# Transformer block: FFN, SSD and attention mixer, cross-attention, FFN

A Trainium2 kernel in Tile, and a series of changes to it. Each change is traced through the code, then its result is given.

The kernel keeps the 1024-token activations transposed, as eight 128-row tiles per 512-token half, each stored as an F32R high part and low part, and projections stream weight tiles and accumulate in PSUM tag "mm". `run` goes through the first feed-forward stage, `ssd`, `attention`, `mix_out`, `xattn` and the last feed-forward stage. In `ssd`, decay sums per head are formed by a matmul against `tri`, turned into `row` and `col` factors by the `sel` columns, and multiplied in `early` to give `seg`, from which the decay matrix L is taken and joined with the masked product `cbm`. TensorE matmuls are chained in program order by manual dependencies, Python generators are interleaved by `merge` on a modelled clock, and Tile orders the other work mainly through tile reads, writes and slots.

## The inputs

The reference program's inputs, by name, type and shape:

~~~text
x: float32 [1, 1024, 1024]
mem: float32 [1, 256, 1024]
ffn1_pre_g: float32 [1, 1024]
ffn1_w_gu: float32 [1, 1024, 5632]
ffn1_w_down: float32 [1, 2816, 1024]
ffn1_post_g: float32 [1, 1024]
mix_pre_g: float32 [1, 1024]
w_in: float32 [1, 1024, 5648]
conv_w: float32 [1, 4, 1536]
conv_b: float32 [1, 1536]
dt_bias: float32 [1, 16]
a_log: float32 [1, 16]
d_skip: float32 [1, 16]
ssd_norm_g: float32 [1, 1024]
attn_norm_g: float32 [1, 1024]
w_out: float32 [1, 2048, 1024]
mix_post_g: float32 [1, 1024]
xa_pre_g: float32 [1, 1024]
mem_g: float32 [1, 1024]
xa_wq: float32 [1, 1024, 1024]
xa_wkv: float32 [1, 1024, 2048]
xa_wo: float32 [1, 1024, 1024]
xa_post_g: float32 [1, 1024]
ffn2_pre_g: float32 [1, 1024]
ffn2_w_gu: float32 [1, 1024, 5632]
ffn2_w_down: float32 [1, 2816, 1024]
ffn2_post_g: float32 [1, 1024]
~~~

## The kernel

This version passes the check below. Parts that the changes do not touch are left out, as marked.

~~~python
from contextlib import ExitStack, contextmanager
import numpy as np
import concourse.bacc as bacc
import concourse.bass as bass
import concourse.tile as tile
from concourse import mybir
from concourse.bass_utils import run_bass_kernel_spmd
F32 = mybir.dt.float32
F32R = mybir.dt.float32r
BF16 = mybir.dt.bfloat16
AF = mybir.ActivationFunctionType
ALU = mybir.AluOpType
AX = mybir.AxisListType
PSUM = bass.MemoryType.PSUM
P = 128
S = 1024
H = 512
KT = 8
D_MODEL = 1024
NFF = 22
MEM = 256
EPS = 1e-6
BIG = 131072.0
PARAMS = [
    ("ffn1_pre_g", 8), ("ffn1_post_g", 8), ("mix_pre_g", 8), ("mix_post_g", 8),
    ("xa_pre_g", 8), ("mem_g", 8), ("xa_post_g", 8), ("ffn2_pre_g", 8), ("ffn2_post_g", 8),
    ("attn_norm_g", 8), ("ssd_norm_g", 8), ("conv_w", 48), ("conv_b", 12), ("d_skip", 8),
    ("dt_bias", 16), ("a_log", 16), ("sel", 10),
]
PCOL = {}
_c = 0
for _n, _w in PARAMS:
    PCOL[_n] = (_c, _w)
    _c += _w
NPAR = _c
CONST_N = 128 * 5
NOSYNC = mybir.DependencyInfo(mybir.DependencyClass.NoSync, mybir.DependencyReason.DATA)
class Kern:
    def __init__(self, nc, tc, ap):
        self.nc, self.tc, self.ap = nc, tc, ap
        self.uid = 0
        self.clock = 0.0
        self.prev = None
        self.floating = None
        self.pins = []
        self.later = []
        self.inlater = False
    def nm(self, base):
        self.uid += 1
        return f"{base}_{self.uid}"
    def t(self, pool, shape, dt, tag, bufs=None):
        kw = {} if bufs is None else {"bufs": bufs}
        return pool.tile(shape, dt, tag=tag, name=self.nm(tag), **kw)
    @contextmanager
    def pools(self, tag, left, right):
        with ExitStack() as st:
            def pool(n, **kw):
                return st.enter_context(
                    self.tc.tile_pool(name=self.nm(tag + n), bufs=1, reuse_waits="tile", **kw)
                )
            yield [pool(n) for n in left] + [pool(n, side="right") for n in right] + [pool("ps", space=PSUM)]
    def par(self, name, i=0, n=1):
        c, _ = PCOL[name]
        return self.params[:, c + i : c + i + n]
    def _after(self, ins, prev):
        self.tc.add_manual_dep(ins, prev.name, NOSYNC, reason="order on TensorE")
# ... lines 67 to 82 left out
    def kp(self, inst):
        if self.inlater:
            self.tc.keep_in_program_order(inst)
    def run_later(self, upto):
# ... lines 87 to 90 left out
        self.inlater = False
    def mm(self, out, lhsT, rhs, start, stop):
        n = 1
        for d in out.shape[1:]:
            n *= d
        dt = rhs.dtype
        cost = n * 0.422 * (4 if dt == F32 else 1)
        if dt == F32R and n < 256:
            cost = 213.0
        self._pe(self.nc.tensor.matmul(out, lhsT, rhs, start=start, stop=stop), cost)
    def tr(self, out, src, ident=None):
        self._pe(self.nc.tensor.transpose(out, src, self.ident if ident is None else ident), 109.0)
    @contextmanager
# ... lines 104 to 110 left out
    def run_all(gen):
        for _ in gen:
            pass
    def merge(self, a, ta, b, tb):
        ca = cb = 0.0
        live = [True, True]
        while live[0] or live[1]:
            i = 0 if live[0] and (not live[1] or ca * tb <= cb * ta) else 1
            t0 = self.clock
            try:
                next((a, b)[i])
            except StopIteration:
                live[i] = False
            d = self.clock - t0
            if i == 0:
                ca += d
            else:
                cb += d
# ... lines 129 to 140 left out
    def wstream(self, srcs, ahead=1):
        q = []
        srcs = list(srcs)
        while srcs or q:
            while srcs and len(q) <= ahead:
                q.append(self.wtile(*srcs.pop(0)))
            yield q.pop(0)
    def split(self, hi, lo, src, eng=None):
        self.kp(self.nc.scalar.copy(hi, src))
        self.kp(
            (eng or self.nc.vector).tensor_tensor(out=lo, in0=src, in1=hi.bitcast(F32), op=ALU.subtract)
        )
    def mm3(self, ps, pairs, first=True, last=True):
        n = len(pairs)
        for i, (wh, wl, xh, xl) in enumerate(pairs):
# ... lines 156 to 178 left out
    def proj_now(self, w, hh):
        g = self.proj(w, hh)
        while True:
            try:
                next(g)
            except StopIteration as e:
                return e.value
    def rms_cols(self, groups, c, ones=None, r2=None):
        nc = self.nc
        ps = self.t(self.msp, [P, H], F32, "ms", bufs=1)
        nb = 0
        for accs in groups:
            for b in range(accs[0].shape[1] // P):
                for i, acc in enumerate(accs):
                    self.mm(
                        ps[:, nb : nb + 1], acc[:, b * P : (b + 1) * P],
                        (self.ones if ones is None else ones)[: acc.shape[0], 0:1], i == 0, i == len(accs) - 1,
                    )
                nb += 1
        if r2 is not None:
            self.kp(nc.vector.tensor_tensor(out=c, in0=ps[:, 0:nb], in1=r2, op=ALU.mult))
            self.kp(nc.vector.tensor_tensor(out=c, in0=c, in1=r2, op=ALU.mult))
            self.kp(nc.scalar.activation(c, c, AF.Sqrt, bias=self.eps))
        else:
            self.kp(nc.scalar.activation(c, ps[:, 0:nb], AF.Sqrt, bias=self.eps))
        self.kp(nc.vector.reciprocal(c, c))
        if r2 is not None:
            self.kp(nc.vector.tensor_tensor(out=c, in0=c, in1=r2, op=ALU.mult))
    def rms_rows(self, c, r):
        nc = self.nc
        pool, tag = self.msp, "ms"
        nb = c.shape[1]
        dg = self.t(self.tp, [P, 4, P], F32, "dg", bufs=1)
        self.kp(
            nc.vector.tensor_tensor(
                out=dg[:, 0:nb, :], in0=self.ident[:, :].unsqueeze(1).to_broadcast([P, nb, P]),
                in1=c.unsqueeze(2).to_broadcast([P, nb, P]), op=ALU.mult,
            )
        )
        ps = self.t(pool, [P, H], F32, tag, bufs=1)
        self.mm(ps[:, 0 : nb * P], self.one, dg[:, 0:nb, :].rearrange("p a b -> p (a b)"), True, True)
        self.kp(nc.scalar.copy(r, ps[:, 0 : nb * P]))
    def sumsq(self, accs, i, src):
        nc = self.nc
        if i < 2:
            self.kp(nc.scalar.square(accs[i], src))
        else:
            sq = self.t(self.tp, [P, H], F32, f"sq{i % 2}")[:, 0 : src.shape[-1]]
            self.kp(nc.scalar.square(sq, src))
            eng = nc.gpsimd if i % 2 else nc.vector
            self.kp(eng.tensor_tensor(out=accs[i % 2], in0=accs[i % 2], in1=sq, op=ALU.add))
    def new_accs(self, n=H):
        return [self.t(self.fp, [P, H], F32, f"acc{i}")[:, 0:n] for i in range(2)]
    def xl(self, hh, dt):
        return self.t(self.xp, [P, H], dt, f"xl{hh}", bufs=KT + 1)
    def resid(self, hh, step, start=0):
        def one(d):
            XH, XL = self.XH[hh][d].bitcast(F32), self.XL[hh][d].bitcast(F32)
            self.XL[hh][d] = self.xl(hh, F32)
            self.kp(self.nc.gpsimd.tensor_tensor(out=self.XL[hh][d], in0=XH, in1=XL, op=ALU.add))
        self.later += [(self.clock + start + step * d, lambda d=d: one(d)) for d in range(KT)]
    def post(self, hh, gname, r2, out=None, step=None, cs=slice(0, H)):
        nc = self.nc
        n = cs.stop - cs.start
        nb = n // P
        accs = self.new_accs(n)
        for d in range(KT):
            self.sumsq(accs, d, self.F[hh][d][:, cs])
        c = self.t(self.tp, [P, 4], F32, "cpost", bufs=2)[:, 0:nb]
        r = self.t(self.fp, [P, H], F32, "rpost", bufs=1)[:, 0:n]
        def cols():
            self.rms_cols([accs], c, r2=None if r2 is None else r2[:, cs.start // P : cs.stop // P])
        def rows():
            self.rms_rows(c, r)
        def apply(d):
            F = self.F[hh][d][:, cs]
            self.kp(
                nc.vector.scalar_tensor_tensor(
                    out=F, in0=F, scalar=self.par(gname, d), in1=r, op0=ALU.mult, op1=ALU.mult
                )
            )
            self.kp(nc.vector.tensor_tensor(out=F, in0=F, in1=self.XL[hh][d][:, cs], op=ALU.add))
            if out is not None:
                nc.sync.dma_start(out=out[d, :, hh * H + cs.start : hh * H + cs.stop], in_=F)
                return
            self.XL[hh][d] = self.xl(hh, F32R)
            self.split(self.XH[hh][d], self.XL[hh][d], F, nc.gpsimd if d % 2 == 0 else nc.vector)
        accs2 = []
        def presum(d):
            if d == 0:
                accs2.extend(self.new_accs())
            self.sumsq(accs2, d, self.F[hh][d])
        T0 = self.clock
        if step is None:
            with self.pinned(T0 + 2500):
                cols()
            with self.pinned(T0 + 6000):
                rows()
            for d in range(KT):
                apply(d)
            if out is None:
                for d in range(KT):
                    presum(d)
                self.pre(hh, accs2, T0 + 23000, T0 + 28000)
            return
        t1, t2, t3 = (6000, 11000, 14000) if step > 4000 else (4500, 9000, 11000)
        q = [(t1, cols), (t2, rows)]
        for d in range(KT):
            t = t3 + step * d
            q.append((t, lambda d=d: apply(d)))
            if out is None:
                q.append((t + 800, lambda d=d: presum(d)))
        if out is None:
            c2 = self.t(self.rp, [P, 4], F32, f"cpre{hh}", bufs=2)
            r2_ = self.t(self.rp, [P, H], F32, f"rpre{hh}", bufs=1)
            q.append((t + t1 + 4000, lambda: self.rms_cols([accs2], c2)))
            q.append((t + t2 + 4000, lambda: self.rms_rows(c2[:, :], r2_)))
            self.next_norm = (r2_, c2)
        self.later += [(T0 + t, f) for t, f in q]
    def flush(self, hh):
        self.run_later(float("inf"))
        self.R[hh], self.C[hh] = self.next_norm
    def pre(self, hh, accs, t1, t2):
        c = self.t(self.rp, [P, 4], F32, f"cpre{hh}", bufs=2)
        r = self.t(self.rp, [P, H], F32, f"rpre{hh}", bufs=1)
        with self.pinned(t1):
            self.rms_cols([accs], c)
        with self.pinned(t2):
            self.rms_rows(c[:, :], r)
        self.R[hh], self.C[hh] = r, c
    def rows_of(self, c, tag, pool, bufs=1):
        r = self.t(pool, [P, c.shape[1] * P], F32, tag, bufs=bufs)
        self.rms_rows(c, r)
        return r
    def dtile(self, src):
# ... lines 314 to 319 left out
    def down(self, blocks, halves, first, cs=slice(0, H)):
        nc = self.nc
        n = cs.stop - cs.start
        for q in range(4):
# ... lines 324 to 329 left out
            for j, (i, k) in enumerate(ks):
                for d, hh, c, ps in out:
# ... lines 332 to 337 left out
                    F = self.F[hh][d][:, cs]
# ... lines 339 to 342 left out
    def new_F(self):
        self.F = [[self.t(self.fp, [P, H], F32, f"F{hh}{d}") for d in range(KT)] for hh in range(2)]
    def ffn(self, wgu, wdn, gpre, gpost, out=None, begin=None):
        nc = self.nc
        with self.pools("ff", ["a"], ["f"]) as (sp, fp, dnp):
# ... lines 348 to 350 left out
            NB = NFF // 2
# ... lines 352 to 356 left out
            def up(t, ps):
# ... lines 358 to 361 left out
                return hi, lo
            def one(f, hh, act):
                t = gate(self.proj_now(next(W), hh), hh)
                act[(f, hh)] = up(t, self.proj_now(next(W), hh))
# ... lines 366 to 375 left out
            W = [(wgu[i], g) for i in idx]
            act = {}
            if begin is None:
                W = self.wstream(W)
# ... lines 380 to 385 left out
            else:
# ... lines 387 to 396 left out
                W = self.wstream(W[3:])
# ... lines 398 to 431 left out
    def ssd(self):
        nc, ap = self.nc, self.ap
        g = self.par("mix_pre_g", 0, 8)
        with self.pools("ss", ["a"], ["b"]) as (ep, sp, pp):
            def evac(ps, u, hh):
                nc.vector.tensor_tensor(out=u[:, hh * H : (hh + 1) * H], in0=ps, in1=self.R[hh], op=ALU.mult)
            def conv(u, ti, out):
                nc.scalar.activation(
                    out, u, AF.Identity, scale=self.par("conv_w", 4 * ti + 3), bias=self.par("conv_b", ti)
                )
                for k in range(3):
                    o = out[:, 3 - k : S]
                    nc.vector.scalar_tensor_tensor(
                        out=o, in0=u[:, 0 : S - 3 + k], scalar=self.par("conv_w", 4 * ti + k), in1=o,
                        op0=ALU.mult, op1=ALU.add,
                    )
            def silu(tiles):
                for x in tiles:
                    nc.scalar.activation(x, x, AF.Silu)
# ... lines 451 to 462 left out
            def dt_weights():
# ... lines 464 to 470 left out
                return w2
            def dt_half(w2, dtT, hh):
                ps = self.t(self.mmp, [32, H], F32, "mm")
                for k in range(KT):
# ... lines 475 to 479 left out
            def dt_cols(dtT):
                pt = self.t(self.msp, [P, 8, 32], F32, "ms", bufs=1)
                for c in range(8):
                    self.tr(pt[:, c, :], dtT[:, c * P : (c + 1) * P], self.ident[0:32, 0:32])
                sb = self.t(ep, [P, 8, 32], F32, "dtw")
                nc.vector.tensor_copy(sb, pt)
                tmp = [self.t(sp, [P, 4, 8, 16], F32, f"yacc{i}") for i in range(2)]
                x, ex, u, m = (tmp[0][:, i] for i in range(4))
                ln, adt = tmp[1][:, 0], tmp[1][:, 1]
                nc.vector.tensor_tensor(out=x, in0=sb[:, :, 0:16], in1=sb[:, :, 16:32], op=ALU.add)
                nc.vector.tensor_tensor(
                    out=x, in0=x,
                    in1=self.par("dt_bias", 0, 16).unsqueeze(1).to_broadcast([P, 8, 16]), op=ALU.add,
                )
                nc.scalar.activation(ex, x, AF.Abs)
                nc.scalar.activation(ex, ex, AF.Exp, scale=-1.0)
                nc.vector.tensor_scalar(out=u, in0=ex, scalar1=1.0, scalar2=None, op0=ALU.add)
                nc.scalar.activation(ln, u, AF.Ln)
                nc.vector.tensor_scalar(out=u, in0=u, scalar1=-1.0, scalar2=None, op0=ALU.add)
                nc.vector.tensor_scalar(out=m, in0=u, scalar1=0.0, scalar2=None, op0=ALU.is_equal)
                nc.vector.tensor_tensor(out=ln, in0=ln, in1=m, op=ALU.add)
                nc.vector.tensor_tensor(out=u, in0=u, in1=m, op=ALU.add)
                nc.vector.reciprocal(u, u)
                nc.vector.tensor_tensor(out=ln, in0=ln, in1=u, op=ALU.mult)
                nc.vector.tensor_tensor(out=ln, in0=ln, in1=ex, op=ALU.mult)
                dt = self.t(sp, [P, 8, 16], F32, "dt")
                nc.vector.scalar_tensor_tensor(
                    out=dt, in0=x, scalar=0.0, in1=ln, op0=ALU.max, op1=ALU.add
                )
                a = self.t(sp, [P, 16], F32, "dta")
                nc.scalar.activation(a, self.par("a_log", 0, 16), AF.Exp)
                nc.vector.scalar_tensor_tensor(
                    out=adt, in0=dt, scalar=-1.0, in1=a[:, :].unsqueeze(1).to_broadcast([P, 8, 16]),
                    op0=ALU.mult, op1=ALU.mult,
                )
                wide = self.t(ep, [P, 8, 4, 8, 4], F32, "zs", bufs=3)
                nc.gpsimd.memset(wide, 0.0)
                for n in range(4):
                    nc.vector.tensor_copy(wide[:, :, :, n, :], adt.rearrange("p c (q h) -> p c q h", q=4))
                wide = wide.rearrange("p c q n h -> p c (q n h)")
                hi = self.t(ep, [P, 8, P], F32R, "zs", bufs=3)
                row = self.t(sp, [P, 8, P], F32R, "csr")
                col = self.t(sp, [P, 8, P], F32R, "csc")
                for b in range(2):
                    ps = self.t(self.msp, [P, 4, P], F32, "ms", bufs=1)
                    for c in range(4):
                        self.mm(ps[:, c, :], wide[:, 4 * b + c, :], self.tri, True, True)
                    self.split(hi[:, 4 * b : 4 * b + 4, :], row[:, 4 * b : 4 * b + 4, :], ps)
                for i, o in ((3, col), (0, row)):
                    nc.vector.tensor_scalar(
                        out=o, in0=row.bitcast(F32), scalar1=self.par("sel", i + 1), scalar2=self.par("sel", i + 2),
                        op0=ALU.mult, op1=ALU.add,
                    )
                    nc.vector.scalar_tensor_tensor(
                        out=o, in0=hi.bitcast(F32), scalar=self.par("sel", i), in1=o.bitcast(F32),
                        op0=ALU.mult, op1=ALU.add,
                    )
                return dt, row, col
            def bc(Bt, Ct):
                cbm = self.t(sp, [P, 8, P], F32, "cbm")
                Bl = self.t(sp, [P, 8, P], F32, "Bl")
                for c in range(8):
                    cs = slice(c * P, (c + 1) * P)
                    ps = self.t(pp, [P, 2, P], F32, "seg", bufs=2)
                    self.mm(ps[:, 0, :], Bt[:, cs], Ct[:, cs], True, True)
                    self.tr(ps[:, 1, :], Bt[:, cs])
                    nc.vector.tensor_tensor(out=cbm[:, c, :], in0=ps[:, 0, :], in1=self.tri, op=ALU.mult)
                    nc.scalar.copy(Bl[:, c, :], ps[:, 1, :])
                    yield
                return Ct, cbm, Bl
            def early(qd, c):
                hs = slice(4 * qd, 4 * qd + 4)
                xs, (Ct, cbm, Bl), (dt, row, col) = env["x", qd], env["g", qd // 2], env["dt"]
                rs = slice(32 * qd, 32 * qd + 16)
                rb = self.t(sp, [P, 4, P], F32R, "rb", bufs=2)
                nc.gpsimd.tensor_tensor(
                    out=rb[rs], in0=row[rs, c, :].bitcast(F32).unsqueeze(1).to_broadcast([16, 4, P]),
                    in1=self.par("sel", 6, 4)[rs].unsqueeze(2).to_broadcast([16, 4, P]), op=ALU.mult,
                )
                seg = self.t(pp, [P, 4, P], F32, "seg", bufs=2)
                self.mm(seg, col[rs, c, :], rb[rs], True, True)
                L = self.t(sp, [P, 4, P], F32, "L", bufs=2)
                nc.scalar.activation(L, seg, AF.Relu, scale=-1.0)
                nc.scalar.activation(L, L, AF.Exp, scale=-1.0)
                E = ed = None
                if c > 0:
                    es = self.t(pp, [P, 4, P], F32, "seg", bufs=2)
                    self.mm(es, self.onesr[32 * qd : 32 * qd + 8, :], rb[32 * qd : 32 * qd + 8], True, True)
                    E = self.t(sp, [P, 4, P], F32, "E", bufs=2)
                    ed = self.t(sp, [P, 4, 1], F32, "ed", bufs=2)
                    nc.scalar.activation(E, es, AF.Exp)
                    nc.scalar.activation(ed, es[:, :, P - 1 : P], AF.Exp)
                cs = slice(c * P, (c + 1) * P)
                xp = self.t(self.msp, [P, 256], F32, "ms", bufs=1)
                for i in range(2):
                    self.tr(xp[:, i * P : (i + 1) * P], xs[i][:, cs])
                xdt = self.t(sp, [P, 4, 64], F32, "xdt", bufs=2)
                nc.vector.tensor_tensor(
                    out=xdt, in0=xp[:, :].rearrange("p (h d) -> p h d", h=4),
                    in1=dt[:, c, hs].unsqueeze(2).to_broadcast([P, 4, 64]), op=ALU.mult,
                )
                M = self.t(sp, [P, 4, P], F32, "M", bufs=2)
                nc.vector.tensor_tensor(
                    out=M, in0=L, in1=cbm[:, c, :].unsqueeze(1).to_broadcast([P, 4, P]), op=ALU.mult
                )
                xdec = None
                if c > 0:
                    nc.vector.tensor_tensor(
                        out=E, in0=E, in1=Ct[:, cs].unsqueeze(1).to_broadcast([P, 4, P]), op=ALU.mult
                    )
                if c < 7:
                    xdec = self.t(sp, [P, 4, 64], F32, "xdec", bufs=2)
                    nc.gpsimd.tensor_tensor(
                        out=xdec, in0=xdt, in1=L[:, :, P - 1 : P].to_broadcast([P, 4, 64]), op=ALU.mult
                    )
                return ed, xdt, M, E, xdec
            def chunk(qd, c, St, ed, xdt, M, CE, xdec):
                xs, Bl = env["x", qd], env["g", qd // 2][2]
                cs = slice(c * P, (c + 1) * P)
                yp = self.t(pp, [P, 2, P], F32, "y", bufs=1)
                Sn = None
                if c < 7:
                    sps = self.t(pp, [P, 4, 64], F32, "st", bufs=1)
                    self.mm(sps, Bl[:, c, :], xdec, True, True)
                    Sn = self.t(sp, [P, 4, 64], F32, "S", bufs=2)
                    if St is None:
                        nc.vector.tensor_copy(Sn, sps)
                    else:
                        nc.gpsimd.tensor_tensor(
                            out=Sn, in0=St, in1=ed.to_broadcast([P, 4, 64]), op=ALU.mult
                        )
                        nc.vector.tensor_tensor(out=Sn, in0=Sn, in1=sps, op=ALU.add)
# ... lines 612 to 622 left out
            def chunks():
                for gr in range(2):
                    if gr:
                        env["g", gr] = yield from bc(*env["bc", gr])
                    order = [(2 * gr + n // 8, n % 8) for n in range(16)]
                    nxt = early(*order[0])
                    yield
                    for n, (qd, c) in enumerate(order):
                        cur, nxt = nxt, None
                        if n < 15:
                            nxt = early(*order[n + 1])
                            yield
                        St = chunk(qd, c, None if c == 0 else St, *cur)
                        if c == 7:
                            ready.append(qd)
                        gates()
                        yield
            ready, yacc = [], []
            def gates():
                while ready and ("z", ready[0]) in env:
                    qd = ready.pop(0)
                    if qd % 2 == 0:
                        if qd == 2:
                            group_norm(0)
                        yacc[:] = [self.t(sp, [P, H], F32, f"yacc{hh}") for hh in range(2)]
                    gate(qd)
            def gate(qd):
                xs, zs = env["x", qd], env["z", qd]
                silu(zs)
# ... lines 652 to 663 left out
            def group_norm(gr):
                c = self.norm_c[gr] = self.t(self.rp, [P, 8], F32, f"cy{gr}")
                self.rms_cols([[y] for y in yacc], c, ones=self.ones512)
# ... lines 667 to 683 left out
            def keys(n0, n1):
                mh, ml, acc, rm = env["mem"]
                if n0 == 0:
                    self.mem_c = self.t(self.rp, [P, 2], F32, "cmem")
                    self.rms_cols([[acc]], self.mem_c)
                    yield
                for n in range(n0, n1):
                    ps = yield from self.kvproj(next(W), mh, ml)
                    if n == 0:
                        self.rms_rows(self.mem_c[:, :], rm)
                    t = self.t(self.tp, [P, H], F32, "sq0")[:, 0:MEM]
                    nc.vector.tensor_tensor(out=t, in0=ps, in1=rm, op=ALU.mult)
                    i = n % 2
                    if i == 0:
                        env["ko"] = self.t(sp, [P, 4, MEM], F32R, "Bt")
                    o = env["ko"]
                    self.split(o[:, i, :], o[:, 2 + i, :], t)
                    if i == 1:
                        for j in range(2):
                            nc.gpsimd.dma_start(out=self.kv_d[n // 2][j], in_=o[:, 2 * j : 2 * j + 2, :])
            env = {}
            gm = self.par("mem_g", 0, 8)
            W = self.wstream(
                [(ap["w_ssd"][i], g) for i in range(24)] + [(ap["w_kv"][i], gm) for i in range(8)]
            )
            def fill_some(gen, n):
                for _ in range(n):
                    next(gen)
                    yield
            def inproj():
                for kind, n in (
                    ("x", 1), ("z", 0), ("bc", 1), ("x", 2), ("z", 1), ("x", 3), ("z", 2), ("z", 3)
                ):
                    out = []
                    if kind == "z":
                        for i in range(2):
                            out.append((yield from z_tile(next(W))))
                    elif kind == "x":
                        for i in range(2):
                            out.append((yield from conv_tile(next(W), 2 * n + i, "xs", 4)))
                        silu(out)
                    else:
                        out.append((yield from conv_tile(next(W), 9, "Bt", 1)))
                        out.append((yield from conv_tile(next(W), 11, "Ct", 2)))
                        silu(out)
                    env[kind, n] = out
                    if (kind, n) == ("z", 2):
                        env["mem"] = mem_prep()
                yield from keys(0, 5)
            us = [self.t(ep, [P, S], F32, "u", bufs=2) for _ in range(2)]
# ... lines 734 to 737 left out
            ]
            dtT = self.t(ep, [P, S], F32, "zs", bufs=3)[0:32, :]
            dtw = dt_weights()
            for i in range(4):
                evac(self.proj_now(next(W), 0), us[i], 0)
            dt_half(dtw, dtT, 0)
            for i, ti in enumerate((8, 10, 0, 1)):
                evac(self.proj_now(next(W), 1), us[i], 1)
                if i == 0:
                    dt_half(dtw, dtT, 1)
                conv(us[i], ti, outs[i])
                if i == 1:
                    silu(outs[0:2])
                    env["dt"] = dt_cols(dtT)
            silu(outs[2:4])
            env["x", 0] = outs[2:4]
            fill = inproj()
            def first():
                env["g", 0] = yield from bc(*outs[0:2])
            self.merge(first(), 3000, fill_some(fill, 12), 1730 * 12 / 2)
            self.merge(chunks(), 68000, fill, 130000)
            gates()
            self.run_all(keys(5, 8))
            group_norm(1)
    def attention(self):
        nc, ap = self.nc, self.ap
        g = self.par("mix_pre_g", 0, 8)
        with self.pools("at", ["a"], []) as (sp, pp):
            turn = [0]
            def tr_tile(shape):
                turn[0] ^= 1
                if turn[0]:
                    return self.t(pp, shape, F32, "tr", bufs=1)
                return self.t(self.msp, shape, F32, "ms", bufs=1)
            oacc = self.t(sp, [64, S], F32, "oacc")
            gm = self.par("mem_g", 0, 8)
            W = self.wstream(
                [(ap["w_qkv"][i], g) for i in range(24)] + [(ap["w_kv"][8 + i], gm) for i in range(8)]
            )
            heads = {}
            def inproj(p):
                QS = [self.t(sp, [P, S], F32R, "qs", bufs=3) for _ in range(2)]
                KH = [self.t(sp, [P, S], F32R, "kh", bufs=3) for _ in range(2)]
                KL = [self.t(sp, [P, S], F32R, "kl", bufs=3) for _ in range(2)]
                V = [self.t(sp, [P, 8, P], F32R, "v", bufs=3) for _ in range(2)]
                heads[p] = (QS, KH, KL, V)
                def evac(ps, hh):
                    t = self.t(sp, [P, H], F32, "ev", bufs=2)
                    nc.vector.tensor_tensor(out=t, in0=ps, in1=self.R[hh], op=ALU.mult)
                    return t
                def vtr(hh, t):
                    ps = tr_tile([P, 4, P])
                    for j in range(4):
                        self.tr(ps[:, j, :], t[:, j * P : (j + 1) * P])
                    src = ps[:, :, :].rearrange("p j (a d) -> p a j d", a=2)
                    for a in range(2):
                        self.split(
                            V[a][:, 4 * hh : 4 * hh + 4, 0:64], V[a][:, 4 * hh : 4 * hh + 4, 64:128], src[:, a]
                        )
                def qevac(t, sl):
                    for a in range(2):
                        src = t[a * 64 : a * 64 + 64, :]
                        dh, dl = QS[a][0:64, sl], QS[a][64:128, sl]
                        nc.scalar.copy(dh, src)
                        nc.vector.tensor_tensor(out=dl, in0=src, in1=dh.bitcast(F32), op=ALU.subtract)
                def kevac(t, sl):
                    for a in range(2):
                        src = t[a * 64 : a * 64 + 64, :]
                        nc.scalar.copy(KH[a][0:64, sl], src)
                        nc.scalar.copy(KH[a][64:128, sl], src)
                        nc.vector.tensor_tensor(
                            out=KL[a][0:64, sl], in0=src, in1=KH[a][0:64, sl].bitcast(F32), op=ALU.subtract
                        )
                        nc.vector.tensor_copy(KL[a][64:128, sl], KL[a][0:64, sl].bitcast(F32))
                h0, h1 = slice(0, H), slice(H, S)
                wq = next(W)
                qevac(evac((yield from self.proj(wq, 0)), 0), h0)
                qevac(evac((yield from self.proj(wq, 1)), 1), h1)
                wk = next(W)
                kevac(evac((yield from self.proj(wk, 0)), 0), h0)
                wv = next(W)
                tv = []
                for hh in range(2):
                    tv.append(evac((yield from self.proj(wv, hh)), hh))
                last = self.proj(wk, 1)
                for n in range(6):
                    next(last)
                    yield
                    if n in (2, 5):
                        vtr(n // 3, tv[n // 3])
                        yield
                kevac(evac((yield from last), 1), h1)
            def scores(p, a, c):
                QS, KH, KL = (x[a] for x in heads[p][:3])
                A = []
                for i in (2 * c, 2 * c + 1):
                    Wd = (i + 1) * P
                    w0 = Wd if Wd <= 512 else P * ((i + 2) // 2)
                    nb = self.t(sp, [P, S + 1], F32, "nb", bufs=2)
                    be = self.t(sp, [P, S], F32, "be", bufs=4)
                    q = QS[:, i * P : (i + 1) * P]
                    for s0, s1 in ((0, w0), (w0, Wd)):
                        n = s1 - s0
                        if not n:
                            continue
                        z = self.t(pp, [P, H], F32, "z", bufs=2)
                        last = s1 == Wd
                        self.mm(z[:, 0:n], q, KH[:, s0:s1], True, False)
                        self.mm(z[:, 0:n], q, KL[:, s0:s1], False, not last)
                        if last:
                            self.mm(z[:, n - P : n], self.identb, self.maskb, False, True)
                        nc.scalar.activation(nb[:, s0:s1], z[:, 0:n], AF.Sigmoid, scale=-0.125)
                        nc.scalar.activation(be[:, s0:s1], z[:, 0:n], AF.Sigmoid, scale=0.125)
                    nc.gpsimd.memset(nb[:, Wd : Wd + 1], 1.0)
                    nc.vector.tensor_tensor_scan(
                        out=nb[:, 0:Wd][:, ::-1], data0=nb[:, 0:Wd][:, ::-1], data1=nb[:, 0:Wd][:, ::-1],
                        initial=1.0, op0=ALU.mult, op1=ALU.bypass,
                    )
                    (nc.gpsimd if i % 2 == 0 else nc.vector).tensor_tensor(
                        out=be[:, 0:Wd], in0=be[:, 0:Wd], in1=nb[:, 1 : Wd + 1], op=ALU.mult
                    )
# ... lines 859 to 861 left out
            def finish(p, a, c, av):
                tl = self.t(self.tp, [P, H], F32, "sq0")[0:64, 0:256]
                o = self.t(sp, [64, 256], F32, "o", bufs=2)
                nc.scalar.copy(tl, av[64:128, :])
                nc.vector.tensor_tensor(out=o, in0=av[0:64, :], in1=tl, op=ALU.add)
                csl = slice(c * 256, (c + 1) * 256)
                nc.sync.dma_start(out=self.mix_d[p][a * 64 : a * 64 + 64, csl], in_=o)
                if p == 0 and a == 0:
# ... lines 870 to 874 left out
            def transpose(p, a, c, A, jj):
# ... lines 876 to 887 left out
                def prod():
                    V = heads[p][3][a]
# ... lines 890 to 904 left out
            def drain(n):
                while len(prods) > n:
                    prods.pop(0)[1]()
                    yield
# ... lines 909 to 913 left out
            def units(p):
                for a in range(2):
                    for c in range(4):
                        A = yield from scores(p, a, c)
# ... lines 918 to 964 left out
    def mix_out(self):
        nc, ap = self.nc, self.ap
        with self.pools("mo", ["a"], ["f"]) as (sp, fp, dnp):
# ... lines 968 to 970 left out
            W = self.wstream(
# ... lines 972 to 994 left out
            R = {0: norm_row(0, 0, 1000), 1: norm_row(1, 0, 2500)}
            self.resid(0, 8000)
            for n, (hh, part) in enumerate(passes):
                X = acts.pop(n)
                if not part:
                    R[2] = norm_row(2, hh, 1000)
                for d0 in range(0, 8, 2):
                    ws = [next(W), next(W)]
                    ps = {}
                    for kk in range(2):
                        for j in range(2):
# ... lines 1006 to 1015 left out
                            F = self.F[hh][d0 + j]
# ... lines 1017 to 1024 left out
                if n == 1:
                    R = {0: norm_row(0, 1, 500), 1: norm_row(1, 1, 1500)}
# ... lines 1027 to 1033 left out
    def xattn(self):
        nc, ap = self.nc, self.ap
        g = self.par("xa_pre_g", 0, 8)
        with self.pools("xf", ["a", "b"], ["f"]) as (sp, sp2, fp, pp):
# ... lines 1038 to 1041 left out
            W = self.wstream(wq + wq[0:4] + wo + wq[4:8] + wo)
# ... lines 1043 to 1058 left out
            def scores(s):
                KH, KL = K[s]
# ... lines 1061 to 1075 left out
            def values(s):
                VH, VL = V[s]
# ... lines 1078 to 1109 left out
            def out_copy(ps, hh):
                F = self.t(fp, [P, H], F32, f"F{len(self.F[hh])}")
                nc.scalar.copy(F, ps)
                self.F[hh].append(F)
# ... lines 1114 to 1118 left out
            for s in range(8):
# ... lines 1120 to 1134 left out
                if s < 7:
# ... lines 1136 to 1138 left out
                    else:
                        self.run_all(step)
                    load(V, s + 1, "v", 1, 2)
            self.F[1] = []
            ws = [next(W), next(W)]
            ps = [self.t(self.mmp, [P, H], F32, "mm") for _ in range(2)]
            v = values(7)
            next(v)
            next(v)
            self.run_all(out_part(ps[0], ws[0], 1, 0, 6))
            self.run_all(v)
            self.run_all(out_part(ps[1], ws[1], 1, 0, 6))
            for d in range(8):
# ... lines 1152 to 1154 left out
                else:
                    x = self.t(self.mmp, [P, H], F32, "mm")
                    self.run_all(out_part(x, next(W), 1, 0, 8))
                    out_copy(x, 1)
            self.flush(0)
            self.post(1, "xa_post_g", None)
    def run(self):
        nc, tc, ap = self.nc, self.tc, self.ap
        with tc.tile_pool(name="const", bufs=1) as cp, tc.tile_pool(name="state", bufs=1, reuse_waits="tile") as xp, \
                tc.tile_pool(name="rp", bufs=1) as rp, tc.tile_pool(name="tp", bufs=1) as tp, \
                tc.tile_pool(name="wp", bufs=1, reuse_waits="tile") as wp, \
                tc.tile_pool(name="mmp", bufs=3, space=PSUM) as mmp, \
                tc.tile_pool(name="msp", bufs=1, space=PSUM) as msp:
            self.rp, self.tp, self.mmp, self.msp = rp, tp, mmp, msp
            self.params = self.t(cp, [P, NPAR], F32, "params")
            nc.sync.dma_start(out=self.params, in_=ap["params"])
            self.XH = [[self.t(xp, [P, H], F32R, f"xh{hh}{d}") for d in range(KT)] for hh in range(2)]
            self.xp, self.wp = xp, wp
            self.XL = [[self.xl(hh, F32R) for d in range(KT)] for hh in range(2)]
            self.R, self.C = [None, None], [None, None]
            self.ident = self.t(cp, [P, P], F32, "ident")
            self.tri = self.t(cp, [P, P], F32, "tri")
            self.ones = self.t(cp, [P, 1], F32, "ones")
            self.ones512 = self.t(cp, [P, 1], F32, "ones512")
            self.onesr = self.t(cp, [P, P], F32R, "onesr")
            self.identb = self.t(cp, [P, P], BF16, "identb")
            self.maskb = self.t(cp, [P, P], BF16, "maskb")
            self.eps = self.t(cp, [P, 1], F32, "eps")
            nc.gpsimd.memset(self.eps, EPS)
            nc.gpsimd.memset(self.ones, 1.0 / D_MODEL)
            nc.gpsimd.memset(self.ones512, 1.0 / 512.0)
            self.one = self.onesr.bitcast(F32)
            nc.gpsimd.memset(self.one, 1.0)
            def consts():
                cst = self.t(self.fp, [P, 3, P], F32, "rpost")
                nc.sync.dma_start(out=cst, in_=ap["consts"])
                nc.scalar.copy(self.ident, cst[:, 0, :])
                nc.scalar.copy(self.tri, cst[:, 1, :])
                nc.scalar.copy(self.identb, cst[:, 0, :])
                nc.scalar.copy(self.maskb, cst[:, 2, :])
                for n in ("ffn1_post_g", "ffn2_post_g"):
                    g = self.par(n, 0, 8)
                    nc.vector.tensor_scalar(out=g, in0=g, scalar1=0.5, scalar2=None, op0=ALU.mult)
            def load_x(hh):
                accs = self.new_accs()
                for d in range(KT):
                    x = self.F[hh][d]
                    nc.sync.dma_start(out=x, in_=ap["xT"][d, :, hh * H : (hh + 1) * H])
                    self.split(self.XH[hh][d], self.XL[hh][d], x)
                    self.sumsq(accs, d, x)
                return accs
            def begin(step):
                if step == 0:
                    self.acc0 = load_x(0)
                else:
# ... lines 1210 to 1218 left out
            self.ssd()
            self.attention()
            self.mix_out()
            self.xattn()
            self.ffn(ap["w_gu2"], ap["w_dn2"], "ffn2_pre_g", "ffn2_post_g", ap["out"])
def _consts():
    i = np.arange(P)
    ident = (i[:, None] == i[None, :]).astype(np.float32)
    tri = (i[:, None] <= i[None, :]).astype(np.float32)
    mask = np.where(i[None, :] >= i[:, None], np.float32(-BIG), np.float32(0.0)).astype(np.float32)
    return np.ascontiguousarray(np.stack([ident, tri, mask], axis=1))
def _select():
    i = np.arange(P) % 32
    n = i // 4
    cols = [n == 0, n == 1, (n == 2) | (n == 3), n == 2, n == 3, n < 2]
    cols = [c.astype(np.float32) for c in cols]
    cols[3], cols[4] = -cols[3], -cols[4]
    return np.stack(cols + [((i % 4 == h) & (n < 4)).astype(np.float32) for h in range(4)], axis=1)
def _tiles(w, cols):
    k = w.shape[0]
    r = w.reshape(k // P, P, w.shape[1])
    return np.ascontiguousarray(np.stack([r[:, :, c : c + P].transpose(1, 0, 2) for c in cols]))
def _dtiles(w):
    k = w.shape[0]
    return np.ascontiguousarray(w.reshape(k // 256, 2, P, 4, 256).transpose(0, 3, 2, 1, 4))
def _cols(v):
    return v.reshape(-1, P).T
def _layout(inp):
    a = {n: np.asarray(v) for n, v in inp.items()}
    x = a["x"][0].T.reshape(KT, P, S)
    m = a["mem"][0].T.reshape(KT, P, MEM).transpose(1, 0, 2)
    par = []
    for n, w in PARAMS:
        v = None if n == "sel" else a[n][0]
        if n == "conv_w":
            par.append(v.reshape(4, 12, P).transpose(2, 1, 0).reshape(P, 48))
        elif n == "d_skip":
            par.append(_cols(np.repeat(v, 64)))
        elif n == "sel":
            par.append(_select())
        elif n in ("dt_bias", "a_log"):
            par.append(np.tile(v[None, :], (P, 1)))
# ... lines 1261 to 1286 left out
def build(arrays):
    nc = bacc.Bacc("TRN2", target_bir_lowering=False, num_devices=1)
    ap = {
        n: nc.dram_tensor(f"in_{n}", v.shape, mybir.dt.from_np(v.dtype), kind="ExternalInput").ap()
        for n, v in arrays.items()
    }
    ap["out"] = nc.dram_tensor("out_h", (KT, P, S), F32, kind="ExternalOutput").ap()
# ... lines 1294 to 1303 left out
~~~

## The check

Each version is built for the chip and then run in the instruction-level simulator with its race detector on. The run must end, and the outputs must be finite and agree with the reference within bounds. A version can fail by a data race (a PSUM bank conflict among them), a semaphore race, a deadlock, NaN or inf, wrong values, a read of memory that it has not written, or a refusal by the build. The simulator fills memory that was never written with NaN and refuses most reads of bytes that still belong to an earlier tile. Tile gives a tile its slot at its first write; tiles of one tag take their slots in the order in which the code first writes them, while other ready work may be reordered; a deadlock over slots is found when the kernel is built.

## Change 1, to the kernel above

~~~diff
--- before.py
+++ after.py
@@ -559,8 +559,7 @@
                 seg = self.t(pp, [P, 4, P], F32, "seg", bufs=2)
                 self.mm(seg, col[rs, c, :], rb[rs], True, True)
                 L = self.t(sp, [P, 4, P], F32, "L", bufs=2)
-                nc.scalar.activation(L, seg, AF.Relu, scale=-1.0)
-                nc.scalar.activation(L, L, AF.Exp, scale=-1.0)
+                nc.scalar.activation(L, seg, AF.Exp)
                 E = ed = None
                 if c > 0:
                     es = self.t(pp, [P, 4, P], F32, "seg", bufs=2)
@@ -1176,6 +1175,7 @@
             self.tri = self.t(cp, [P, P], F32, "tri")
             self.ones = self.t(cp, [P, 1], F32, "ones")
             self.ones512 = self.t(cp, [P, 1], F32, "ones512")
+            self.sutri = self.t(cp, [P, P], F32R, "sutri")
             self.onesr = self.t(cp, [P, P], F32R, "onesr")
             self.identb = self.t(cp, [P, P], BF16, "identb")
             self.maskb = self.t(cp, [P, P], BF16, "maskb")
@@ -1186,12 +1186,13 @@
             self.one = self.onesr.bitcast(F32)
             nc.gpsimd.memset(self.one, 1.0)
             def consts():
-                cst = self.t(self.fp, [P, 3, P], F32, "rpost")
+                cst = self.t(self.fp, [P, 4, P], F32, "rpost")
                 nc.sync.dma_start(out=cst, in_=ap["consts"])
                 nc.scalar.copy(self.ident, cst[:, 0, :])
                 nc.scalar.copy(self.tri, cst[:, 1, :])
+                nc.scalar.copy(self.sutri, cst[:, 2, :])
                 nc.scalar.copy(self.identb, cst[:, 0, :])
-                nc.scalar.copy(self.maskb, cst[:, 2, :])
+                nc.scalar.copy(self.maskb, cst[:, 3, :])
                 for n in ("ffn1_post_g", "ffn2_post_g"):
                     g = self.par(n, 0, 8)
                     nc.vector.tensor_scalar(out=g, in0=g, scalar1=0.5, scalar2=None, op0=ALU.mult)
@@ -1225,8 +1226,9 @@
     i = np.arange(P)
     ident = (i[:, None] == i[None, :]).astype(np.float32)
     tri = (i[:, None] <= i[None, :]).astype(np.float32)
+    sut = (i[:, None] > i[None, :]).astype(np.float32)
     mask = np.where(i[None, :] >= i[:, None], np.float32(-BIG), np.float32(0.0)).astype(np.float32)
-    return np.ascontiguousarray(np.stack([ident, tri, mask], axis=1))
+    return np.ascontiguousarray(np.stack([ident, tri, sut, mask], axis=1))
 def _select():
     i = np.arange(P) % 32
     n = i // 4
~~~

The change computes L as Exp of seg in one activation, without the earlier Relu clamp, and inserts a strictly lower-triangular plane into the constants, copied to a new sutri tile, moving the mask plane to index 3. Two things are to be checked: whether every entry of L that cbm zeroes is finite when M is formed, and whether maskb still receives the mask plane through the wider cst.

`adt` is minus `dt` times `a`, with `a` an exponential and `dt` a softplus, so both factors are positive. The matmul of `col` and `rb` gives `seg[s, l]` = cs[l] − cs[s]. That is at most 0 for l ≥ s, and for l < s it is the positive sum of a·dt over up to 127 positions. A float32 exponential overflows above 88.7, which an average a·dt of 0.7 reaches. At x = 0 softplus is 0.693, so a rate of 2 accumulates 176. No printed line bounds the sum for any of the 16 heads or 8 chunks.

The removed Relu with `scale=-1.0` sent exactly these entries to 0, which made L equal to 1 there. Now `nc.scalar.activation(L, seg, AF.Exp)` writes inf below the diagonal wherever the sum passes 88.7. `cbm` is 0 there through `self.tri`, and inf times 0 would make M NaN.

`_consts` stacks ident, tri, sut, mask, and `cst` at [P, 4, P] is 2 KiB per partition, the size of the other "rpost" tiles. `cst[:, 3, :]` is the mask, so `maskb` is right. The break is the Exp over `seg`.

Verdict: it produces NaN or inf.

Result: the version produced NaN or inf.

~~~text
NonfiniteError: dt.float32@seg_933_5676_set:[[512, 128], [1, 512]]_acted has 13004 nonfinite elements, 19.842529296875%
~~~

## Change 2, to the kernel above

~~~diff
--- before.py
+++ after.py
@@ -33,7 +33,6 @@
     PCOL[_n] = (_c, _w)
     _c += _w
 NPAR = _c
-CONST_N = 128 * 5
 NOSYNC = mybir.DependencyInfo(mybir.DependencyClass.NoSync, mybir.DependencyReason.DATA)
 class Kern:
     def __init__(self, nc, tc, ap):
@@ -513,15 +512,19 @@
                     op0=ALU.mult, op1=ALU.mult,
                 )
                 wide = self.t(ep, [P, 8, 4, 8, 4], F32, "zs", bufs=3)
-                nc.gpsimd.memset(wide, 0.0)
-                for n in range(4):
-                    nc.vector.tensor_copy(wide[:, :, :, n, :], adt.rearrange("p c (q h) -> p c q h", q=4))
-                wide = wide.rearrange("p c q n h -> p c (q n h)")
+                ah, al = (self.t(sp, [P, 8, 4, 4], F32R, f"adt{i}") for i in range(2))
+                adt = adt.rearrange("p c (q h) -> p c q h", q=4)
+                nc.scalar.copy(ah, adt)
+                nc.vector.tensor_tensor(out=al, in0=adt, in1=ah.bitcast(F32), op=ALU.subtract)
+                for n in range(8):
+                    nc.vector.tensor_copy(wide[:, :, :, n, :], (ah if n < 4 else al).bitcast(F32))
+                return dt, wide.rearrange("p c q n h -> p c (q n h)")
+            def dt_sums(dt, wide):
                 hi = self.t(ep, [P, 8, P], F32R, "zs", bufs=3)
                 row = self.t(sp, [P, 8, P], F32R, "csr")
                 col = self.t(sp, [P, 8, P], F32R, "csc")
                 for b in range(2):
-                    ps = self.t(self.msp, [P, 4, P], F32, "ms", bufs=1)
+                    ps = self.t(pp, [P, 4, P], F32, "seg", bufs=2)
                     for c in range(4):
                         self.mm(ps[:, c, :], wide[:, 4 * b + c, :], self.tri, True, True)
                     self.split(hi[:, 4 * b : 4 * b + 4, :], row[:, 4 * b : 4 * b + 4, :], ps)
@@ -550,11 +553,11 @@
             def early(qd, c):
                 hs = slice(4 * qd, 4 * qd + 4)
                 xs, (Ct, cbm, Bl), (dt, row, col) = env["x", qd], env["g", qd // 2], env["dt"]
-                rs = slice(32 * qd, 32 * qd + 16)
+                rs = slice(32 * qd, 32 * qd + 32)
                 rb = self.t(sp, [P, 4, P], F32R, "rb", bufs=2)
                 nc.gpsimd.tensor_tensor(
-                    out=rb[rs], in0=row[rs, c, :].bitcast(F32).unsqueeze(1).to_broadcast([16, 4, P]),
-                    in1=self.par("sel", 6, 4)[rs].unsqueeze(2).to_broadcast([16, 4, P]), op=ALU.mult,
+                    out=rb[rs], in0=row[rs, c, :].bitcast(F32).unsqueeze(1).to_broadcast([32, 4, P]),
+                    in1=self.par("sel", 6, 4)[rs].unsqueeze(2).to_broadcast([32, 4, P]), op=ALU.mult,
                 )
                 seg = self.t(pp, [P, 4, P], F32, "seg", bufs=2)
                 self.mm(seg, col[rs, c, :], rb[rs], True, True)
@@ -564,7 +567,7 @@
                 E = ed = None
                 if c > 0:
                     es = self.t(pp, [P, 4, P], F32, "seg", bufs=2)
-                    self.mm(es, self.onesr[32 * qd : 32 * qd + 8, :], rb[32 * qd : 32 * qd + 8], True, True)
+                    self.mm(es, self.side[rs], rb[rs], True, True)
                     E = self.t(sp, [P, 4, P], F32, "E", bufs=2)
                     ed = self.t(sp, [P, 4, 1], F32, "ed", bufs=2)
                     nc.scalar.activation(E, es, AF.Exp)
@@ -748,13 +751,17 @@
                 conv(us[i], ti, outs[i])
                 if i == 1:
                     silu(outs[0:2])
-                    env["dt"] = dt_cols(dtT)
+                    dt_wide = dt_cols(dtT)
             silu(outs[2:4])
             env["x", 0] = outs[2:4]
             fill = inproj()
             def first():
+                env["dt"] = dt_sums(*dt_wide)
+                yield
                 env["g", 0] = yield from bc(*outs[0:2])
-            self.merge(first(), 3000, fill_some(fill, 12), 1730 * 12 / 2)
+            for _ in range(14):
+                next(fill)
+            self.merge(first(), 3800, fill_some(fill, 14), 1730 * 14 / 2)
             self.merge(chunks(), 68000, fill, 130000)
             gates()
             self.run_all(keys(5, 8))
@@ -1177,6 +1184,7 @@
             self.ones = self.t(cp, [P, 1], F32, "ones")
             self.ones512 = self.t(cp, [P, 1], F32, "ones512")
             self.onesr = self.t(cp, [P, P], F32R, "onesr")
+            self.side = self.t(cp, [P, P], F32R, "side")
             self.identb = self.t(cp, [P, P], BF16, "identb")
             self.maskb = self.t(cp, [P, P], BF16, "maskb")
             self.eps = self.t(cp, [P, 1], F32, "eps")
@@ -1190,6 +1198,7 @@
                 nc.sync.dma_start(out=cst, in_=ap["consts"])
                 nc.scalar.copy(self.ident, cst[:, 0, :])
                 nc.scalar.copy(self.tri, cst[:, 1, :])
+                nc.vector.tensor_copy(self.side, self.par("sel", 5).to_broadcast([P, P]))
                 nc.scalar.copy(self.identb, cst[:, 0, :])
                 nc.scalar.copy(self.maskb, cst[:, 2, :])
                 for n in ("ffn1_post_g", "ffn2_post_g"):
@@ -1230,10 +1239,11 @@
 def _select():
     i = np.arange(P) % 32
     n = i // 4
-    cols = [n == 0, n == 1, (n == 2) | (n == 3), n == 2, n == 3, n < 2]
+    one, hi = n % 2 == 0, n // 2 % 2 == 0
+    cols = [one & hi, one & ~hi, ~one, ~one & hi, ~one & ~hi, one]
     cols = [c.astype(np.float32) for c in cols]
     cols[3], cols[4] = -cols[3], -cols[4]
-    return np.stack(cols + [((i % 4 == h) & (n < 4)).astype(np.float32) for h in range(4)], axis=1)
+    return np.stack(cols + [(i % 4 == h).astype(np.float32) for h in range(4)], axis=1)
 def _tiles(w, cols):
     k = w.shape[0]
     r = w.reshape(k // P, P, w.shape[1])
~~~

The change splits adt into two F32R parts that fill wide, moves the cumulative sums into a later dt_sums, and widens the decay matmuls to 32 rows using new sel columns and side. Two things are to be checked: whether wide and hi get their "zs" slots without a circular wait against dtT and the z tiles, and whether sel and side count each of the 32 rows correctly in seg and es.

Tag "zs" has three slots in `ep`. `dtT` is written first, then `wide` in `dt_cols`, and `hi` in `dt_sums` on the first `next` of `first()`, which `merge` takes first because 0 <= 0. The 14 earlier `next(fill)` stay in ("x", 1): two conv tiles of two halves each, and a projection yields at least six times, as `for n in range(6):` over `next(last)` needs, so at least 24 yields. `hi` therefore takes the third slot ahead of any z tile. The last readers of `dtT`, `wide` and `hi` are transposes, eight matmuls and the `sel` passes; none waits for a z tile, so no circle forms.

Row 32q + 4n + h of the sums holds `ah` for n < 4 and `al` for n ≥ 4; all eight n are written, so the memset is not missed. `row` is hi at n = 0, 4, lo at 2, 6, and 1 at odd n. `col` is 1 at even n, −hi at 1, 5 and −lo at 3, 7. `seg` thus counts each of eight terms once. `side` is 1 at even n only, so `es` keeps the four positive terms.

Verdict: it passes the check.

Result: the version passed the check.

## Change 3, to the kernel above

~~~diff
--- before.py
+++ after.py
@@ -559,8 +559,7 @@
                 seg = self.t(pp, [P, 4, P], F32, "seg", bufs=2)
                 self.mm(seg, col[rs, c, :], rb[rs], True, True)
                 L = self.t(sp, [P, 4, P], F32, "L", bufs=2)
-                nc.scalar.activation(L, seg, AF.Relu, scale=-1.0)
-                nc.scalar.activation(L, L, AF.Exp, scale=-1.0)
+                nc.scalar.activation(L, seg, AF.Exp)
                 E = ed = None
                 if c > 0:
                     es = self.t(pp, [P, 4, P], F32, "seg", bufs=2)
@@ -579,8 +578,9 @@
                     in1=dt[:, c, hs].unsqueeze(2).to_broadcast([P, 4, 64]), op=ALU.mult,
                 )
                 M = self.t(sp, [P, 4, P], F32, "M", bufs=2)
-                nc.vector.tensor_tensor(
-                    out=M, in0=L, in1=cbm[:, c, :].unsqueeze(1).to_broadcast([P, 4, P]), op=ALU.mult
+                nc.vector.scalar_tensor_tensor(
+                    out=M, in0=L, scalar=1.0, in1=cbm[:, c, :].unsqueeze(1).to_broadcast([P, 4, P]),
+                    op0=ALU.min, op1=ALU.mult,
                 )
                 xdec = None
                 if c > 0:
@@ -1176,6 +1176,7 @@
             self.tri = self.t(cp, [P, P], F32, "tri")
             self.ones = self.t(cp, [P, 1], F32, "ones")
             self.ones512 = self.t(cp, [P, 1], F32, "ones512")
+            self.sutri = self.t(cp, [P, P], F32R, "sutri")
             self.onesr = self.t(cp, [P, P], F32R, "onesr")
             self.identb = self.t(cp, [P, P], BF16, "identb")
             self.maskb = self.t(cp, [P, P], BF16, "maskb")
@@ -1186,7 +1187,7 @@
             self.one = self.onesr.bitcast(F32)
             nc.gpsimd.memset(self.one, 1.0)
             def consts():
-                cst = self.t(self.fp, [P, 3, P], F32, "rpost")
+                cst = self.t(self.fp, [P, 4, P], F32, "rpost")
                 nc.sync.dma_start(out=cst, in_=ap["consts"])
                 nc.scalar.copy(self.ident, cst[:, 0, :])
                 nc.scalar.copy(self.tri, cst[:, 1, :])
@@ -1225,8 +1226,9 @@
     i = np.arange(P)
     ident = (i[:, None] == i[None, :]).astype(np.float32)
     tri = (i[:, None] <= i[None, :]).astype(np.float32)
+    sut = (i[:, None] > i[None, :]).astype(np.float32)
     mask = np.where(i[None, :] >= i[:, None], np.float32(-BIG), np.float32(0.0)).astype(np.float32)
-    return np.ascontiguousarray(np.stack([ident, tri, mask], axis=1))
+    return np.ascontiguousarray(np.stack([ident, tri, sut, mask], axis=1))
 def _select():
     i = np.arange(P) % 32
     n = i // 4
~~~

The change takes L directly as Exp of seg, applies a minimum with 1.0 while forming M, and inserts a strictly lower-triangular plane into the constants beside a declared sutri tile. Two things are to be checked: whether the plane at cst[:, 2, :] that maskb copies is the mask attention needs, and whether every use of L, in M and in xdec, sees finite values of at most one.

`_consts` now stacks ident, tri, sut, mask, while `consts()` keeps `nc.scalar.copy(self.maskb, cst[:, 2, :])`. Index 2 is `sut`: 1 where row exceeds column, 0 elsewhere, instead of −BIG where column is at least row. In attention, `self.mm(z[:, n - P : n], self.identb, self.maskb, False, True)` would hide nothing and add 1 to allowed scores. `sutri` is never written or read. This gives wrong values, but `run` calls `self.ssd()` before `self.attention()`, so another fault is met first.

`seg[s, l]` is cs[l] − cs[s] with falling sums, so for l < s it is the positive sum of a·dt over up to 127 positions. An average of 0.7 passes 88.7, where a float32 exponential overflows, and no printed line bounds it. `nc.scalar.activation(L, seg, AF.Exp)` therefore stores inf in L. The minimum comes only afterwards, while M is formed.

`xdec` reads only l = 127, where `seg` is at most 0, and min(inf, 1) times 0 is 0. The minimum would turn this inf into 1 before it meets `cbm`, but the check fails a version for inf, at the Exp over `seg`.

Verdict: it produces NaN or inf.

Result: the version produced NaN or inf.

~~~text
NonfiniteError: dt.float32@seg_933_5675_set:[[512, 128], [1, 512]]_acted has 13004 nonfinite elements, 19.842529296875%
~~~
